# A change to a kernel

A Trainium2 kernel in raw Bass. Each change is traced through the code before it is run; then its result is given, and at the end why.

## The inputs

From the reference program:

~~~python
D_MODEL = 1024
BATCH = 1
SEQ = 256
DEPTH = 2
NSA_HEADS = 8
NSA_KV_HEADS = 2
HEAD_DIM = 64
HPG = NSA_HEADS // NSA_KV_HEADS
CMP_LEN = 32
CMP_STRIDE = 16
CMP_HIDDEN = 256
SEL_LEN = 64
N_SEL = 16
WINDOW = 512
Q_BLOCK = 128
NSA_WIDTH = NSA_HEADS * HEAD_DIM
CONV_CH = D_MODEL // 2
CONV_WIDTH = 31
Q_COLS = NSA_WIDTH
KV_COLS = 3 * 2 * NSA_KV_HEADS * HEAD_DIM
GATE_COLS = 3 * NSA_HEADS
IN0_COLS = Q_COLS + KV_COLS + GATE_COLS + 2 * CONV_CH
MIX0_WIDTH = NSA_WIDTH + CONV_CH
GMLP_WIDTH = D_MODEL
GMLP_GROUPS = 8
GMLP_CHUNK = 128
DENSE_FF = 2816
N_EXPERTS = 8
TOP_K = 2
EXPERT_FF = 3584
MOE_BLOCK = 256
EPS = 1e-6
N_EVEN = (DEPTH + 1) // 2
N_ODD = DEPTH // 2
kernel_name = 'hybrid_nsa_conformer_gmlp_moe'
_drawn_inputs = setup_inputs
def setup_inputs(seed: int = 0) -> dict:
    key = jax.random.key(seed)
    keys = jax.random.split(key, 32)
    D = D_MODEL
    NE = N_EVEN
    NO = N_ODD
    def nrm(i, shape, scale):
        return jax.random.normal(keys[i], shape, jnp.float32) * scale
    return {
        'x': nrm(0, (BATCH, SEQ, D), 1.0),
        'norm_mix_pre': 1.0 + nrm(1, (DEPTH, D), 0.02),
        'norm_mix_post': 1.0 + nrm(2, (DEPTH, D), 0.02),
        'norm_ffn_pre': 1.0 + nrm(3, (DEPTH, D), 0.02),
        'norm_ffn_post': 1.0 + nrm(4, (DEPTH, D), 0.02),
        'nsa_conv_w_in': nrm(5, (NE, D, IN0_COLS), D ** -0.5),
        'cmp_pe': nrm(6, (NE, 2, CMP_LEN, HEAD_DIM), 0.1),
        'cmp_w1': nrm(7, (NE, 2, CMP_LEN * HEAD_DIM, CMP_HIDDEN), (CMP_LEN * HEAD_DIM) ** -0.5),
        'cmp_b1': nrm(8, (NE, 2, CMP_HIDDEN), 0.01),
        'cmp_w2': nrm(9, (NE, 2, CMP_HIDDEN, HEAD_DIM), CMP_HIDDEN ** -0.5),
        'cmp_b2': nrm(10, (NE, 2, HEAD_DIM), 0.01),
        'conv_w': nrm(11, (NE, CONV_WIDTH, 1, CONV_CH), CONV_WIDTH ** -0.5),
        'conv_b': nrm(12, (NE, CONV_CH), 0.01),
        'conv_ln_g': 1.0 + nrm(13, (NE, CONV_CH), 0.02),
        'conv_ln_b': nrm(14, (NE, CONV_CH), 0.01),
        'nsa_conv_w_out': nrm(15, (NE, MIX0_WIDTH, D), MIX0_WIDTH ** -0.5),
        'ffn_w_gate': nrm(16, (NE, D, DENSE_FF), D ** -0.5),
        'ffn_w_up': nrm(17, (NE, D, DENSE_FF), D ** -0.5),
        'ffn_w_down': nrm(18, (NE, DENSE_FF, D), DENSE_FF ** -0.5),
        'gmlp_w_in': nrm(19, (NO, D, 2 * GMLP_WIDTH), D ** -0.5),
        'gmlp_ln_g': 1.0 + nrm(20, (NO, GMLP_WIDTH), 0.02),
        'gmlp_ln_b': nrm(21, (NO, GMLP_WIDTH), 0.01),
        'gmlp_w_s': nrm(22, (NO, GMLP_GROUPS, GMLP_CHUNK, GMLP_CHUNK), GMLP_CHUNK ** -0.5),
        'gmlp_b_s': 1.0 + nrm(23, (NO, GMLP_GROUPS, GMLP_CHUNK), 0.01),
        'gmlp_w_out': nrm(24, (NO, GMLP_WIDTH, D), GMLP_WIDTH ** -0.5),
        'moe_w_router': nrm(25, (NO, D, N_EXPERTS), D ** -0.5),
        'moe_w_gate': nrm(26, (NO, N_EXPERTS, D, EXPERT_FF), D ** -0.5),
        'moe_w_up': nrm(27, (NO, N_EXPERTS, D, EXPERT_FF), D ** -0.5),
        'moe_w_down': nrm(28, (NO, N_EXPERTS, EXPERT_FF, D), EXPERT_FF ** -0.5),
    }
def setup_inputs(seed=0):
    import zlib
    import numpy as np
    out = dict(_drawn_inputs(seed))
    spreads = {}
    factors = {'cmp_b1': 8.0,
     'cmp_b2': 2.83,
     'gmlp_ln_g': 64.0,
     'gmlp_ln_b': 190.096,
     'gmlp_b_s': 64.0,
     'conv_ln_b': 3.02}
    for name, (base, spread) in spreads.items():
        noise = np.random.default_rng([zlib.crc32(name.encode()), seed]).standard_normal(out[name].shape)
        drawn = base * np.exp(spread * noise) if base else spread * noise
        out[name] = __import__('jax').numpy.asarray(drawn.astype(out[name].dtype))
    for name, factor in factors.items():
        out[name] = (out[name] * factor).astype(out[name].dtype)
    return out
~~~

## The kernel

This version passes the check below. Parts that the changes do not touch are left out, as marked.

~~~python
from contextlib import ExitStack
import concourse.bass as bass
from concourse import mybir
F32 = mybir.dt.float32
F32R = mybir.dt.float32r
I32 = mybir.dt.int32
ALU = mybir.AluOpType
ACT = mybir.ActivationFunctionType
AX = mybir.AxisListType
P = 128
T = 2
S = T * P
D = 1024
KC = D // P
HEADS, KV_HEADS, HD = 8, 2, 64
# ... lines 16 to 18 left out
GATES = 3 * HEADS
CONV_CH, CONV_W = 512, 31
CC = CONV_CH // P
CMP_LEN, CMP_STRIDE, CMP_HID = 32, 16, 256
# ... lines 23 to 25 left out
FFN_BLOCKS = FF // 256
GM = 1024
NE = 8
# ... lines 29 to 40 left out
U_FFN = 17
U_GM = U_FFN + 3 * FFN_BLOCKS
U_GMO = U_GM + 8
U_MOE = U_GMO + 4
# ... lines 45 to 48 left out
V_MIX, V_FFN, V_CB, V_CG, V_CLB, V_B1, V_PE, V_BS, V_B2K = 0, 16, 32, 36, 40, 44, 48, 80, 88
V_ROWS = 89
# ... lines 51 to 67 left out
    before = 0 if s >= RING1 else raw_count(max(k for k in range(U_MOE) if k % RING1 == s))
    return before + 16 * (m // RING2 + 1)
def program(nc, x, norm_mix_pre, norm_mix_post, norm_ffn_pre, norm_ffn_post, nsa_conv_w_in, cmp_pe,
# ... lines 71 to 74 left out
    with ctx:
        def sb(name, shape, dt=F32):
            return ctx.enter_context(nc.sbuf_tensor(name, shape, dt))
        def sem(name):
            return ctx.enter_context(nc.semaphore(name))
# ... lines 80 to 84 left out
        gpost = sb("gpost", [P, D])
# ... lines 86 to 88 left out
        ident = sb("ident", [P, P])
        vec = sb("vec", [P, V_ROWS])
        st = sb("st", [P, 80])
        neg_half = sb("neg_half", [P, 2])
        flag = sb("flag", [P, 2 * NE + 1], I32)
        ps = ctx.enter_context(nc.psum_tensor("ps", [P, 8, 512], F32))
        uT_h = ra[:, 0:2048].rearrange("p (c t) -> p c t", c=KC)
        uT_l = ra[:, 2048:4096].rearrange("p (c t) -> p c t", c=KC)
# ... lines 97 to 125 left out
        atmp = take(S)
# ... lines 127 to 136 left out
        z1 = area[:, 0:2048].rearrange("p (t n) -> p t n", t=T)
        z2 = area[:, 2048:4096].rearrange("p (t n) -> p t n", t=T)
        ws = area[:, 4096:5120].rearrange("p (g s) -> p g s", g=8)
        wsT = area[:, 5120:6144].rearrange("p (g s) -> p g s", g=8)
        ln_g = area[:, 6144:7168]
        ln_b = area[:, 7168:8192]
        sg, hbuf = area[:, 8192:8704], area[:, 8704:9216]
        iota, tri, ones = area[:, 6144:6400], area[:, 6400:6528], area[:, 6528:6656]
        sel01 = area[:, 7168:7680].rearrange("p (t j) -> p t j", t=T)
# ... lines 146 to 151 stand in the diff
        def y_part(part, i, q):
            if i:
                return ht[:, part, 512 * q:512 * q + 512]
            return ra[:, 2048 * part + 1024 + 512 * q:2048 * part + 1536 + 512 * q]
        raw_in = [sem(f"raw_in{i}") for i in range(SLOTS)]
        hi_done, lo_done, unit_used = sem("hi_done"), sem("lo_done"), sem("unit_used")
        x_in, vec_in, small_in, post_in, gm_in = sem("x_in"), sem("vec_in"), sem("small_in"), sem("post_in"), sem("gm_in")
        router_in, stored = sem("router_in"), sem("stored")
        consts, vec_ps, vec_sb = sem("consts"), sem("vec_ps"), sem("vec_sb")
        ss_done, xn_done, xT_ps = sem("ss_done"), sem("xn_done"), sem("xT_ps")
# ... lines 162 to 168 stand in the diff
        kv_ps, kc_sb, vc_sb = sem("kv_ps"), sem("kc_sb"), sem("vc_sb")
        sc_ps, sc_sb, ex_sb, pc_sb = sem("sc_ps"), sem("sc_sb"), sem("ex_sb"), sem("pc_sb")
        pcT_ps, pcT_sb, oc_ps, oc_sb = sem("pcT_ps"), sem("pcT_sb"), sem("oc_ps"), sem("oc_sb")
        s_ps, s_sb, p_sb, pT_ps = sem("s_ps"), sem("s_sb"), sem("p_sb"), sem("pT_ps")
        pT_sbA, pT_sbV, o_ps, o_sb = sem("pT_sbA"), sem("pT_sbV"), sem("o_ps"), sem("o_sb")
        conv_pool, conv_vec = sem("conv_pool"), sem("conv_vec")
        cn_ps, cn_sb, cnT_ps, y2_sb = sem("cn_ps"), sem("cn_sb"), sem("cnT_ps"), sem("y2_sb")
        oT_ps, mh_done, ml_done = sem("oT_ps"), sem("mh_done"), sem("ml_done")
        pss_done, tile0_ps = sem("pss_done"), sem("tile0_ps")
        sg_done, h_done, hT_ps, hh_done, hl_done = (
            sem("sg_done"), sem("h_done"), sem("hT_ps"), sem("hh_done"), sem("hl_done"))
# ... lines 180 to 185 stand in the diff
        pt_ps, pt_sb = sem("pt_ps"), sem("pt_sb")
        msg_done, mh_ok, mhT_ps, mhh_done, mhl_done = (
            sem("msg_done"), sem("mh_ok"), sem("mhT_ps"), sem("mhh_done"), sem("mhl_done"))
        yh_done = [sem(f"yh_done{q}") for q in range(2)]
        comb_ps = [sem(f"comb_ps{k}") for k in range(2 * T)]
        yl_done, acc_done = sem("yl_done"), sem("acc_done")
        act_chain, dve_chain, pool_chain = sem("act_chain"), sem("dve_chain"), sem("pool_chain")
        class Chain:
            def __init__(self, eng, s):
                self.eng, self.sem, self.n, self.more = eng, s, 0, 0
            def link(self, ins):
                ins.then_inc(self.sem, 1)
                self.n += 1
                self.wait()
            def add(self, ins):
                ins.then_inc(self.sem, 1)
                self.n += 1
            def wait(self):
                self.eng.wait_ge(self.sem, self.n + self.more)
# ... lines 205 to 208 left out
        def _(sp):
# ... lines 210 to 219 left out
            for r, src in rows:
                sp.dma_start(vec_rows[r:r + src.shape[0], :], src).then_inc(vec_in, 16)
# ... lines 222 to 225 left out
            def load(k, parts, it=0):
                if k >= RING1:
                    sp.wait_ge(lo_done, k - RING1 + 1 + 9 * it)
                for dst, src in parts:
                    sp.dma_start(dst, src).then_inc(raw_in[raw_slot(k)], 16)
# ... lines 231 to 246 left out
            def load_gu(k, half, b, it=0):
                dst = raw[:, raw_slot(k), :].rearrange("p (c u n) -> p c u n", c=4, u=2)
# ... lines 249 to 268 left out
            for j in range(8):
                cb = (j // 2 + 2) % 4
# ... lines 271 to 277 left out
            def load_pair(it):
                m = 0
                def one(e, w, c0, n, col0, cols):
                    nonlocal m
                    sp.wait_ge(lo_done, U_MOE + m - RING2 + 1 + 2 * MOE_UNITS * it)
                    src = w[bass.ds(e, 1), :, c0:c0 + n, col0:col0 + cols].rearrange("o p c n -> (o p) c n")
# ... lines 284 to 305 left out
        def _(pool):
# ... lines 307 to 339 left out
            for cc in (3,):
# ... lines 341 to 344 left out
                for j in range(1, CONV_W):
# ... lines 346 to 349 left out
                    g.tensor_tensor(yT[:, cc, :], yT[:, cc, :], ptmp, ALU.add).then_inc(pool_chain, 1)
# ... lines 351 to 359 left out
            pool.wait_ge(ws_in, 16)
# ... lines 361 to 364 left out
            pool.wait_ge(gyT_ps, 4)
# ... lines 366 to 376 left out
        def _(act):
            a = nc.scalar
            ch = Chain(act, act_chain)
            def split_hi(k, it=0):
# ... lines 381 to 383 left out
                a.activation(w_hi[:, k % PARTS, :], raw[:, raw_slot(k), :], ACT.Copy).then_inc(hi_done, 1)
            def moe_hi(m, it):
                act.wait_ge(raw_in[moe_slot(m)], moe_count(m) + 16 * (2 * MOE_UNITS // RING2) * it)
                act.wait_ge(unit_used, U_MOE + m - PARTS + 1 + 2 * MOE_UNITS * it)
                a.activation(w_hi[:, (U_MOE + m) % PARTS, :], raw[:, moe_slot(m), :], ACT.Copy).then_inc(hi_done, 1)
            w2 = cmp_w2[0].rearrange("k (h p) n -> k p h n", p=P)
            for h in range(2):
                act.dma_start(w2k[:, :, h * HD:h * HD + HD], w2[0]).then_inc(small_in, 16)
            act.dma_start(w2v[:, :, :], w2[1]).then_inc(small_in, 16)
            act.dma_start(wgate.rearrange("p (c n) -> p c n", c=KC),
                          nsa_conv_w_in[0].rearrange("(c p) n -> p c n", p=P)[:, :, QC + KVC:QC + KVC + GATES]
# ... lines 395 to 401 stand in the diff
                    else:
                        act.wait_ge(x_new, 2 * (n - 1) + t + 1)
                    a.activation(xn[:, t, :], xres[:, t, :], ACT.Square,
                                 accum_out=st[:, t:t + 1]).then_inc(ss_done, 1)
# ... lines 406 to 411 stand in the diff
                    if c % 2 == 0:
                        act.wait_ge(xT_ps, 4 * n + c // 2 + 1)
                    ins = a.activation(uT_h[:, c, :], ps[:, c // 2, (c % 2) * S:(c % 2) * S + S], ACT.Copy,
# ... lines 415 to 421 stand in the diff
                            act.wait_ge(tile0_ps, n + 1)
                        else:
                            act.wait_ge(unit_used, used)
                        a.activation(xn[:, t, :].rearrange("p (h n) -> p h n", h=2), ps[:, 2 * t:2 * t + 2, :],
                                     ACT.Square, accum_out=st[:, 4 + t:5 + t]).then_inc(pss_done, 1)
# ... lines 427 to 435 stand in the diff
            for k in range(4):
                split_hi(k)
            act.wait_ge(unit_used, 2)
            a.activation(yT[:, 0:2, :], ps[:, 5, :].rearrange("p (c t) -> p c t", c=2), ACT.Sigmoid).then_inc(glu_sig, 1)
            split_hi(4)
            split_hi(5)
            act.wait_ge(unit_used, 4)
            a.activation(yT[:, 2:4, :], ps[:, 7, :].rearrange("p (c t) -> p c t", c=2), ACT.Sigmoid).then_inc(glu_sig, 1)
            split_hi(6)
            act.wait_ge(unit_used, U_CMP_IN + 1)
            a.activation(ktmp[:, 0:2, :], ps[:, 2, :].rearrange("p (k t) -> p k t", k=2),
                         ACT.Copy).then_inc(proj_sb, 1)
            split_hi(7)
            for u in range(2):
                act.wait_ge(unit_used, U_Q + u + 1)
                a.activation(qT[:, 2 * u:2 * u + 2, :],
                             ps[:, u, :].rearrange("p (c t) -> p c t", c=2),
                             ACT.Copy, scale=float(HD) ** -0.5).then_inc(proj_sb, 1)
                split_hi(8 + u)
            for u in range(2):
                act.wait_ge(unit_used, U_SLC + u + 1)
                a.activation(ktmp[:, 2 + u, :], ps[:, (3, 7)[u], 0:S], ACT.Copy).then_inc(proj_sb, 1)
                a.activation(vv[u][:, :, :], ps[:, (5, 2)[u], 0:256].rearrange("p (t n) -> p t n", t=T),
                             ACT.Copy).then_inc(proj_sb, 1)
# ... lines 460 to 472 stand in the diff
                a.activation(hnat[0:NG, kv, :], ps[0:NG, HIDDEN[kv], 0:CMP_HID], ACT.Copy).then_inc(hn_sb, 1)
                split_hi(13 + kv)
            for kv in range(2):
                act.wait_ge(hcT_ps, kv + 1)
                for h in range(2):
                    b1 = V_B1 + 2 * kv + h
                    a.activation(hc[:, kv, h, :], ps[:, (2, 6)[kv], h * NG:h * NG + NG], ACT.Gelu_apprx_tanh,
                                 bias=vec[:, b1:b1 + 1]).then_inc(hc_sb, 1)
            split_hi(15)
            act.wait_ge(kv_ps, 1)
            a.activation(kcT[:, :], ps[:, 5, 0:NG], ACT.Identity, bias=vec[:, V_B2K:V_B2K + 1]).then_inc(kc_sb, 1)
            act.wait_ge(sc_sb, 1)
            a.activation(prob[:, 0:240], prob[:, 0:240], ACT.Exp).then_inc(ex_sb, 1)
            for b in range(4):
                act.wait_ge(pcT_ps, b + 1)
                a.activation(pcT[0:NCMP, 4 * b:4 * b + 4, :], ps[0:NCMP, 4 + b, :].rearrange("p (q t) -> p q t", q=4),
                             ACT.Copy).then_inc(pcT_sb, 1)
            for m in range(8):
# ... lines 491 to 498 left out
                a.activation(probT[:, 0:512], ps[:, 4, :], ACT.Copy).then_inc(pT_sbA, 1)
            for b in range(2):
                act.wait_ge(oT_ps, b + 1)
                a.activation(uT_h[:, 2 * b:2 * b + 2, :], ps[:, 4 + b, :].rearrange("p (c t) -> p c t", c=2),
                             ACT.Copy).then_inc(mh_done, 1)
            for t in range(2):
                act.wait_ge(cnT_ps, t + 1)
                for cc in (2 * t, 2 * t + 1):
                    a.activation(y2[:, cc, :], ps[:, 6 + t, (cc % 2) * S:(cc % 2) * S + S], ACT.Silu,
                                 bias=vec[:, V_CLB + cc:V_CLB + cc + 1],
                                 scale=vec[:, V_CG + cc:V_CG + cc + 1]).then_inc(act_chain, 1)
                    ch.n += 1
                ch.wait()
                a.activation(uT_h[:, 4 + 2 * t:6 + 2 * t, :], y2[:, 2 * t:2 * t + 2, :], ACT.Copy).then_inc(mh_done, 1)
# ... lines 513 to 520 stand in the diff
            def ffn_hT(b):
                act.wait_ge(hT_ps, b + 1)
                a.activation(ht[:, 0, 0:512], ps[:, 6, :], ACT.Copy).then_inc(hh_done, 1)
            split_hi(20)
            act.wait_ge(unit_used, 19)
            ffn_silu(0)
# ... lines 527 to 532 left out
                split_hi(k0 + 4, it)
                ffn_hT(b)
            ffn_block(1, 19)
            with act.Fori(0, 2) as it:
                for j in range(3):
                    ffn_block(it * 3 + (2 + j), U_FFN + 5 + 3 * j, it)
# ... lines 539 to 549 stand in the diff
                if cb == 0:
                    for b in range(2):
                        act.wait_ge(wsT_ps, b + 1)
                        a.activation(wsT[:, 4 * b:4 * b + 4, :], ps[:, b, :].rearrange("p (g t) -> p g t", g=4),
                                     ACT.Copy).then_inc(wsT_sb, 1)
                act.wait_ge(unit_used, k + 2)
                z = z2 if cb < 2 else z1
                for t in range(T):
                    a.activation(z[:, t, (cb % 2) * 512:(cb % 2) * 512 + 512], ps[:, 4 + 2 * (cb % 2) + t, :],
                                 ACT.Gelu_apprx_tanh).then_inc(z_sb, 1)
                if cb < 3:
                    split_hi(k + 4)
            for b in range(4):
                act.wait_ge(gyT_ps, b + 1)
                a.activation(uT_h[:, 2 * b:2 * b + 2, :], ps[:, 4 + b, :].rearrange("p (c t) -> p c t", c=2),
# ... lines 565 to 576 stand in the diff
                act.wait_ge(unit_used, U_MOE + MOE_UNITS * (e + 1))
                for i in range(nt):
                    for q in range(2):
                        ins = a.activation(y_part(0, i, q), ps[:, 2 * i + q, :], ACT.Copy)
                        if i == nt - 1:
                            ins.then_inc(yh_done[q], 1)
            def gather_hi(e, nt):
                gf = V_FFN + KC
# ... lines 585 to 588 left out
                for c in range(KC):
# ... lines 590 to 594 left out
            def blocks(e, j, it, nt):
                act.wait_ge(pt_ps, e + 1)
                a.activation(pt01[:, 0:nt, :], ps[:, 4, 0:nt * S].rearrange("p (i t) -> p i t", i=nt),
                             ACT.Copy).then_inc(pt_sb, 1)
                m0 = MOE_UNITS * j
                def silu(b):
                    g_b = 3 if b == 0 else 6 * b + 1
                    act.wait_ge(unit_used, U_MOE + g_b + 1 + MOE_UNITS * e)
# ... lines 603 to 622 left out
            with act.Fori(0, NE // 2) as it:
                for j in range(2):
# ... lines 625 to 627 left out
                    act.wait_ge(routed, 1)
                    last = act.value_load(flag[0:1, bass.ds(e + NE, 1)], min_val=0, max_val=2)
# ... lines 630 to 636 left out
                            moe_hi(MOE_UNITS * j + 2, it)
                            blocks(e, j, it, nt)
            last = act.value_load(flag[0:1, 2 * NE:2 * NE + 1], min_val=0, max_val=2)
            for nt in (1, 2):
                with act.If(last == nt):
# ... lines 642 to 648 stand in the diff
            ch = Chain(dve, dve_chain)
            link = ch.link
            rs_n = [0]
            def split_lo(k, it=0):
                dve.wait_ge(hi_done, k + 1 + 9 * it)
                v.tensor_tensor(w_lo[:, k % PARTS, :], raw[:, raw_slot(k), :],
                                w_hi[:, k % PARTS, :].bitcast(F32), ALU.subtract).then_inc(lo_done, 1)
            def moe_lo(m, it):
                dve.wait_ge(hi_done, U_MOE + m + 1 + 2 * MOE_UNITS * it)
                s = (U_MOE + m) % PARTS
                v.tensor_tensor(w_lo[:, s, :], raw[:, moe_slot(m), :], w_hi[:, s, :].bitcast(F32),
                                ALU.subtract).then_inc(lo_done, 1)
            def rsqrt(dst, src, scale):
                v.tensor_scalar(dst, src, scale, EPS, ALU.mult, ALU.add).then_inc(rs_in, 1)
                rs_n[0] += 1
                dve.wait_ge(rs_out, rs_n[0])
            def pre_norm(n, k=None):
                for t in range(T):
                    dve.wait_ge(ss_done, 2 * n + t + 1)
                    rsqrt(st[:, 2 + t:3 + t], st[:, t:t + 1], 1.0 / D)
                    v.tensor_scalar(xn[:, t, :], xres[:, t, :], st[:, 2 + t:3 + t], None, ALU.mult).then_inc(xn_done, 1)
                if k is not None:
                    split_lo(k)
                g0 = (V_MIX, V_FFN)[n % 2] + KC * (n // 2)
                for c in range(KC):
                    if c % 2 == 0:
                        dve.wait_ge(uh_done, 4 * n + c // 2 + 1)
                    ins = v.scalar_tensor_tensor(out=uT_l[:, c, :], in0=ps[:, c // 2, (c % 2) * S:(c % 2) * S + S],
                                                 scalar=vec[:, g0 + c:g0 + c + 1], in1=uT_h[:, c, :].bitcast(F32),
                                                 op0=ALU.mult, op1=ALU.subtract)
                    if c % 2:
                        ins.then_inc(ul_done, 1)
            def post_norm(n):
                dve.wait_ge(post_in, 16 * (n + 1))
                for t in range(T):
                    dve.wait_ge(pss_done, 2 * n + t + 1)
                    rsqrt(st[:, 6 + t:7 + t], st[:, 4 + t:5 + t], 1.0 / D)
                    if n < 3:
                        src = ps[:, 2 * t:2 * t + 2, :]
                        dst = xn[:, t, :].rearrange("p (h n) -> p h n", h=2)
                        g = gpost[:, :].rearrange("p (h n) -> p h n", h=2)
                    else:
                        src, dst, g = acc[:, t, :], xn[:, t, :], gpost[:, :]
                    link(v.scalar_tensor_tensor(out=dst, in0=src, scalar=st[:, 6 + t:7 + t],
                                                in1=g, op0=ALU.mult, op1=ALU.mult))
                    v.tensor_tensor(xres[:, t, :], xres[:, t, :], xn[:, t, :], ALU.add).then_inc(x_new, 1)
# ... lines 695 to 706 left out
            def conv_steps(lo, hi):
                for s_ in range(lo, hi):
# ... lines 709 to 711 left out
                    for cc, j in ((0, s_), (1, s_), (2, s_ - LATE)):
# ... lines 713 to 718 left out
                        else:
                            ins = v.scalar_tensor_tensor(out=yT[:, cc, :], in0=cT[:, cc, j:j + S], scalar=w,
                                                         in1=yT[:, cc, :], op0=ALU.mult, op1=ALU.add)
                        ch.add(ins)
            def compressor_input():
                dve.wait_ge(dup_ps, 1)
                for kv in range(2):
                    for g in range(2):
                        for r in range(2):
                            pr = slice(HD * r, HD * r + HD)
                            src = ps[pr, (4, 6)[kv], g * S:g * S + S].rearrange("p (m i) -> p m i", i=CMP_STRIDE)
                            for h in range(2):
                                dst = xcmp[pr, kv, 8 * h:8 * h + 8, g, :]
# ... lines 732 to 833 left out
            for m in range(8):
# ... lines 835 to 837 left out
                if m == 6:
                    ch.wait()
                    v.tensor_copy(st[:, 61:62], yT[:, 2, 0:1]).then_inc(conv_vec, 1)
                att_out(m)
            for b in range(2):
                dve.wait_ge(mh_done, 1 + b)
                v.tensor_tensor(uT_l[:, 2 * b:2 * b + 2, :], ps[:, 4 + b, :].rearrange("p (c t) -> p c t", c=2),
                                uT_h[:, 2 * b:2 * b + 2, :].bitcast(F32), ALU.subtract).then_inc(ml_done, 1)
            for t in range(T):
# ... lines 847 to 851 left out
                v.tensor_scalar(cn[:, t, :], ps[:, 6 + t, :], st[:, o + 6:o + 7], st[:, o + 7:o + 8],
                                ALU.subtract, ALU.mult).then_inc(cn_sb, 1)
            for t in range(2):
                dve.wait_ge(mh_done, t + 3)
                v.tensor_tensor(uT_l[:, 4 + 2 * t:6 + 2 * t, :], y2[:, 2 * t:2 * t + 2, :],
                                uT_h[:, 4 + 2 * t:6 + 2 * t, :].bitcast(F32), ALU.subtract).then_inc(ml_done, 1)
# ... lines 858 to 862 left out
            def ffn_h(b):
                for t in range(T):
                    dve.wait_ge(sg_done, 2 * b + (t + 1))
                    v.tensor_tensor(hbuf[:, t * 256:t * 256 + 256], sg[:, t * 256:t * 256 + 256],
                                    ps[:, 4 + t, 256:512], ALU.mult).then_inc(h_done, 1)
            def ffn_hT(b):
                dve.wait_ge(hh_done, b + 1)
                v.tensor_tensor(ht[:, 1, 0:512], ps[:, 6, :], ht[:, 0, 0:512].bitcast(F32), ALU.subtract).then_inc(hl_done, 1)
# ... lines 871 to 880 left out
            with dve.Fori(0, 2) as it:
                for j in range(3):
                    ffn_block(it * 3 + (2 + j), U_FFN + 5 + 3 * j, it)
            for b in range(8, FFN_BLOCKS):
                ffn_block(b, 16 + 3 * b)
# ... lines 886 to 896 stand in the diff
                    for t in range(T):
                        for h in range(2):
                            ch.add(v.bn_stats(st[:, 44 + 6 * h:50 + 6 * h], z2[:, t, h * 512:h * 512 + 512]))
# ... lines 900 to 919 stand in the diff
                                uT_h[:, 2 * b:2 * b + 2, :].bitcast(F32), ALU.subtract).then_inc(gl_done, 1)
            split_lo(60)
            split_lo(61)
            post_norm(2)
            pre_norm(3)
            dve.wait_ge(wr_hi, 1)
            v.tensor_tensor(ht[:, 1, 0:KC * NE], gpost[:, 512:576], ht[:, 0, 0:KC * NE].bitcast(F32),
                            ALU.subtract).then_inc(wr_lo, 1)
            def small(i):
                return rt[:, 16 * i:16 * i + 16].rearrange("p (t e) -> p t e", t=T)
            lg, eq, mk1, mk2, io8, mm, _, mr, pos, cnt = (small(i) for i in range(10))
            col = rt[:, 160:176]
# ... lines 932 to 941 stand in the diff
                link(v.tensor_tensor(eq, eq, io8, ALU.mult))
                link(v.tensor_reduce(idx, eq, AX.X, ALU.min))
                link(v.tensor_tensor(mk, io8, over(idx), ALU.is_equal))
            top(col[:, 0:2], col[:, 4:6], mk1)
            link(v.scalar_tensor_tensor(out=lg, in0=mk1, scalar=-3e38, in1=lg, op0=ALU.mult, op1=ALU.add))
            top(col[:, 2:4], col[:, 4:6], mk2)
            v.tensor_tensor(st[:, 40:42], col[:, 2:4], col[:, 0:2], ALU.subtract).then_inc(ex_in, 1)
            link(v.tensor_tensor(mm, mk1, mk2, ALU.add))
            link(v.tensor_tensor(mr, mm, over(st[:, 2:4]), ALU.mult))
            v.tensor_copy(eq, mm).then_inc(m_done, 1)
            dve.wait_ge(ex_out, 1)
            link(v.tensor_scalar(col[:, 0:2], st[:, 42:44], 1.0, None, ALU.add))
            link(v.reciprocal(col[:, 0:2], col[:, 0:2]))
            link(v.tensor_tensor(col[:, 2:4], col[:, 0:2], st[:, 42:44], ALU.mult))
            link(v.tensor_tensor(mk1, mk1, over(col[:, 0:2]), ALU.mult))
            link(v.tensor_tensor(mk2, mk2, over(col[:, 2:4]), ALU.mult))
            link(v.memset(w_out, 0.0))
            link(v.tensor_tensor(w_out[:, :, 1:NE + 1], mk1, mk2, ALU.add))
            dve.wait_ge(pos_ps, 1)
            link(v.tensor_copy(pos, ps[:, 5, 0:T * NE].rearrange("p (t e) -> p t e", t=T)))
            two, last = cnt[:, 0, :], rt[:, 176:176 + NE + 1]
            link(v.tensor_scalar(two, ps[:, 5, T * NE:(T + 1) * NE], float(ONE_TILE), None, ALU.is_gt))
            link(v.memset(last, 0.0))
# ... lines 965 to 971 stand in the diff
                        ins = v.tensor_scalar(dst[:, t, 0:nt * P], iota[:, 0:nt * P], pos[:, t, bass.ds(e, 1)],
                                              m[:, t, bass.ds(e, 1)], ALU.is_equal, ALU.mult)
                ins.then_inc(sel_done, 1)
            def y_lo(e, nt):
                for i in range(nt):
                    for q in range(2):
                        if i == 0:
                            dve.wait_ge(yh_done[q], e + 1)
                        ins = v.tensor_tensor(y_part(1, i, q), ps[:, 2 * i + q, :],
                                              y_part(0, i, q).bitcast(F32), ALU.subtract)
                        if i == nt - 1:
                            ins.then_inc(yl_done, 1)
            def gather_lo(e, nt):
                gf, w = V_FFN + KC, nt * P
                for c in range(KC):
# ... lines 987 to 989 left out
                    ins = v.scalar_tensor_tensor(
# ... lines 991 to 994 left out
            def add_out(e):
                for t in range(T):
                    for q in range(2):
                        dve.wait_ge(comb_ps[2 * t + q], e + 1)
                        a_ = acc[:, t, q * 512:q * 512 + 512]
                        v.scalar_tensor_tensor(out=a_, in0=ps[:, (2, 0)[t] + q, :], scalar=w_out[:, t, bass.ds(e + 1, 1)],
                                               in1=a_, op0=ALU.mult, op1=ALU.add).then_inc(acc_done, 1)
            def blocks(e, j, it, nt):
                m0 = MOE_UNITS * j
                def h(b):
                    dve.wait_ge(msg_done, MOE_BLOCKS * e + (b + 1))
                    for i in range(nt):
                        ins = v.tensor_tensor(eh[:, i, :], esg[:, i, :], ps[:, 5 + 2 * i, :], ALU.mult)
                    ins.then_inc(mh_ok, 1)
                def hT(b):
                    dve.wait_ge(mhh_done, MOE_BLOCKS * e + (b + 1))
                    for i in range(nt):
                        ins = v.tensor_tensor(ht[:, 1, 512 * i:512 * i + 512], ps[:, 4 + 2 * i, :],
# ... lines 1013 to 1058 left out
        def _(pe):
            t_ = nc.tensor
            def mm3(dst, lh, ll, rh, rl, start, stop):
                t_.matmul(dst, lh, rh, start=start, stop=False)
                t_.matmul(dst, lh, rl, start=False, stop=False)
                return t_.matmul(dst, ll, rh, start=False, stop=stop)
# ... lines 1065 to 1070 left out
            def pre_norm(n):
                for t in range(T):
                    pe.wait_ge(xn_done, 2 * n + t + 1)
                    for c in range(KC):
                        last = t_.transpose(ps[:, c // 2, (c % 2) * S + t * P:(c % 2) * S + t * P + P],
                                            xn[:, t, c * P:c * P + P], ident[:, :])
                        if t == T - 1 and c % 2:
                            last.then_inc(xT_ps, 1)
# ... lines 1079 to 1090 left out
            def out_proj(k0, j0, j1):
                for j in range(j0, j1):
                    h, l = views(k0 + j, 2)
                    def mm(kk, t):
                        c = 2 * j + kk
                        for q in range(2):
                            last = mm3(ps[:, 2 * t + q, :], uT_h[:, c, t * P:t * P + P], uT_l[:, c, t * P:t * P + P],
                                       h[:, kk, q * 512:q * 512 + 512], l[:, kk, q * 512:q * 512 + 512],
                                       c == 0, c == KC - 1)
                        return last
                    by_tile(mm, j == 3)
# ... lines 1102 to 1104 left out
            t_.transpose(ps[:, 7, P:P + CC * CONV_W], cw_rows[0:CC * CONV_W, :],
                         ident[0:CC * CONV_W, 0:CC * CONV_W]).then_inc(vec_ps, 1)
# ... lines 1107 to 1112 left out
            def rows_proj(dst, t, wh, wl):
                for c in range(KC):
                    last = mm3(dst, uT_h[:, c, t * P:t * P + P], uT_l[:, c, t * P:t * P + P],
                               wh(c), wl(c), c == 0, c == KC - 1)
                return last
# ... lines 1118 to 1138 left out
            pe.wait_ge(proj_sb, 1)
# ... lines 1140 to 1142 left out
            for u in range(2):
# ... lines 1144 to 1146 left out
                cols_proj(ps[:, (3, 7)[u], 0:S], h, l, 0)
                for t in range(T):
                    last = rows_proj(ps[:, (5, 2)[u], t * P:t * P + P], t,
                                     lambda c: h[:, c, P:2 * P], lambda c: l[:, c, P:2 * P])
                last.then_inc(unit_used, 1)
# ... lines 1152 to 1164 stand in the diff
                h, l = views(U_CW1 + j, 8)
                for c in range(8):
                    cx = 8 * (j % 2) + c
                    last = mm3(ps[0:NG, HIDDEN[kv], 0:CMP_HID], xc_h[:, kv, cx, :], xc_l[:, kv, cx, :],
                               h[:, c, :], l[:, c, :], cx == 0, cx == 15)
                last.then_inc(unit_used, 1)
            for kv in range(2):
                pe.wait_ge(hn_sb, kv + 1)
                if kv == 1:
                    pe.wait_ge(proj_sb, 9)
                for hh in range(2):
                    last = t_.transpose(ps[:, (2, 6)[kv], hh * NG:hh * NG + NG], hnat[0:NG, kv, hh * P:hh * P + P],
# ... lines 1177 to 1189 left out
            pe.wait_ge(proj_sb, 10)
# ... lines 1191 to 1332 left out
            pe.wait_ge(x_new, 4)
            pre_norm(2)
# ... lines 1335 to 1338 left out
            pe.wait_ge(ws_masked, 1)
            for g in range(8):
                last = t_.transpose(ps[:, g // 4, (g % 4) * P:(g % 4) * P + P], ws[:, g, :], ident[:, :])
                if g % 4 == 3:
                    last.then_inc(wsT_ps, 1)
# ... lines 1344 to 1376 stand in the diff
            mk = rt[:, 80:96].rearrange("p (t e) -> p t e", t=T)
            t_.matmul(ps[:, 5, 0:NE], tri[:, :], mk[:, 0, :], start=True, stop=True)
            t_.matmul(ps[:, 5, NE:2 * NE], tri[:, :], mk[:, 1, :], start=True, stop=False)
            t_.matmul(ps[:, 5, NE:2 * NE], ones[:, :], mk[:, 0, :], start=False, stop=True)
            t_.matmul(ps[:, 5, 2 * NE:3 * NE], ones[:, :], mk[:, 0, :], start=True, stop=False)
            t_.matmul(ps[:, 5, 2 * NE:3 * NE], ones[:, :], mk[:, 1, :], start=False, stop=True).then_inc(pos_ps, 1)
            def gather(e, nt):
                w = nt * P
                pe.wait_ge(sel_done, e + 1)
                for c in range(KC):
# ... lines 1387 to 1402 left out
            def blocks(e, j, it, nt):
# ... lines 1404 to 1410 left out
                def moe_unit(m, c):
                    m += MOE_UNITS * j
                    pe.wait_ge(lo_done, U_MOE + m + 1 + 2 * MOE_UNITS * it)
# ... lines 1414 to 1494 left out
~~~

## The check

Each version is built for the chip and then run in the instruction-level simulator with its race detector on. The run must end, and the outputs must be finite and agree with the reference within bounds. A version can fail by a data race, a semaphore race, a deadlock, NaN or inf, wrong values, a read of memory that it has not written, or a refusal by the build. The simulator fills memory that was never written with NaN and refuses most reads of bytes that still belong to an earlier tile.

## Change 1, to the kernel above

~~~diff
--- before.py
+++ after.py
@@ -146,6 +146,7 @@
         selr = area[:, 7680:8192].rearrange("p (t j) -> p t j", t=T)
         esg = area[:, 8192:9216].rearrange("p (i n) -> p i n", i=2)
         eh = area[:, 9216:10240].rearrange("p (i n) -> p i n", i=2)
+        lgT = eh[:, 0, 0:S]
         router = gpost[:, 512:576].rearrange("p (c e) -> p c e", c=KC)
         rt = gpost[:, 576:1024]
         acc = xn
@@ -162,7 +163,7 @@
         uh_done, ul_done, x_new = sem("uh_done"), sem("ul_done"), sem("x_new")
         ws_in, route_consts = sem("ws_in"), sem("route_consts")
         dup_ps, rs_in, rs_out = sem("dup_ps"), sem("rs_in"), sem("rs_out")
-        wg_hi, wg_lo, gates_ps = sem("wg_hi"), sem("wg_lo"), sem("gates_ps")
+        wg_hi, wg_lo, gates_ps, gT_sb = sem("wg_hi"), sem("wg_lo"), sem("gates_ps"), sem("gT_sb")
         proj_sb, xcmp_sb, glu_sig, glu_sb = sem("proj_sb"), sem("xcmp_sb"), sem("glu_sig"), sem("glu_sb")
         xch_done, xcl_done, hc_sb = sem("xch_done"), sem("xcl_done"), sem("hc_sb")
         hn_sb, hcT_ps = sem("hn_sb"), sem("hcT_ps")
@@ -180,6 +181,7 @@
         ws_masked, wsT_ps, wsT_sb, z_sb = sem("ws_masked"), sem("wsT_ps"), sem("wsT_sb"), sem("z_sb")
         z2_done, mixed_ps, gy_done, gyT_ps = sem("z2_done"), sem("mixed_ps"), sem("gy_done"), sem("gyT_ps")
         gh_done, gl_done = sem("gh_done"), sem("gl_done")
+        lgT_sb = sem("lgT_sb")
         wr_hi, wr_lo, lg_ps, ex_in, ex_out = sem("wr_hi"), sem("wr_lo"), sem("lg_ps"), sem("ex_in"), sem("ex_out")
         m_done, pos_ps, routed = sem("m_done"), sem("pos_ps"), sem("routed")
         sel_done, gath_ps, xgh_done, xgl_done = sem("sel_done"), sem("gath_ps"), sem("xgh_done"), sem("xgl_done")
@@ -395,7 +397,7 @@
                           ).then_inc(small_in, 16)
             act.dma_start(b2v[0:NCMP, :], cmp_b2[0, 1:2, :].partition_broadcast(NCMP)).then_inc(small_in, 16)
             act.dma_start(gpost[:, :], norm_mix_post[0:1, :].partition_broadcast(P)).then_inc(post_in, 16)
-            def pre_norm(n, k=None):
+            def pre_norm(n, k=None, loads=()):
                 for t in range(T):
                     if n == 0:
                         act.wait_ge(x_in, 16)
@@ -406,6 +408,8 @@
                 g0 = (V_MIX, V_FFN)[n % 2] + KC * (n // 2)
                 if n == 0:
                     act.wait_ge(vec_sb, 1)
+                for dst, src, s_ in loads:
+                    act.dma_start(dst, src).then_inc(s_, 16)
                 if k is not None:
                     split_hi(k)
                 for c in range(KC):
@@ -415,7 +419,7 @@
                                        scale=vec[:, g0 + c:g0 + c + 1])
                     if c % 2:
                         ins.then_inc(uh_done, 1)
-            def post_norm(n, nxt, used=None):
+            def post_norm(n, used=None):
                 for t in range(T):
                     if n < 3:
                         if t == 0:
@@ -427,9 +431,6 @@
                     else:
                         a.activation(ra[:, t * D:(t + 1) * D], acc[:, t, :],
                                      ACT.Square, accum_out=st[:, 4 + t:5 + t]).then_inc(pss_done, 1)
-                if nxt is not None:
-                    act.wait_ge(x_new, 2 * n + 2)
-                    act.dma_start(gpost[:, :], nxt.partition_broadcast(P)).then_inc(post_in, 16)
             pre_norm(0)
             act.wait_ge(small_in, 16 * SMALL_LOADS)
             a.activation(ht[:, 0, 0:KC * GATES], wgate, ACT.Copy).then_inc(wg_hi, 1)
@@ -460,13 +461,15 @@
                 split_hi(10 + u)
             act.wait_ge(xcmp_sb, 1)
             act.wait_ge(gates_ps, 1)
+            a.activation(atmp[0:GATES, :], ps[0:GATES, 0, 0:S], ACT.Sigmoid).then_inc(gT_sb, 1)
             a.activation(ra[:, 0:960], probT[:, 0:960], ACT.Copy).then_inc(xch_done, 1)
             act.wait_ge(dup_ps, 2)
             for u in range(2):
                 a.activation(kT[u][:, :, :], ps[:, (4, 6)[u], :].rearrange("p (g t) -> p g t", g=2),
                              ACT.Copy).then_inc(proj_sb, 1)
+            act.wait_ge(gates_ps, 2)
             a.activation(gates[:, :, :], ps[:, 0, 0:T * GATES].rearrange("p (t n) -> p t n", t=T),
-                         ACT.Sigmoid).then_inc(proj_sb, 1)
+                         ACT.Copy).then_inc(proj_sb, 1)
             split_hi(12)
             for kv in range(2):
                 act.wait_ge(unit_used, U_CW1 + 2 * kv + 2)
@@ -513,8 +516,8 @@
             split_hi(16)
             split_hi(17)
             split_hi(18)
-            post_norm(0, norm_ffn_post[0:1, :], U_FFN)
-            pre_norm(1, 19)
+            post_norm(0, U_FFN)
+            pre_norm(1, 19, [(gpost[:, :], norm_ffn_post[0:1, :].partition_broadcast(P), post_in)])
             def ffn_silu(b):
                 for t in range(T):
                     a.activation(sg[:, t * 256:t * 256 + 256], ps[:, 4 + t, 0:256], ACT.Silu).then_inc(sg_done, 1)
@@ -539,11 +542,11 @@
             for b in range(8, FFN_BLOCKS):
                 ffn_block(b, 16 + 3 * b)
             split_hi(51)
-            post_norm(1, norm_mix_post[1:2, :], U_GM)
-            act.dma_start(ws[:, :, :], gmlp_w_s[0].rearrange("g t s -> t g s")).then_inc(ws_in, 16)
-            act.dma_start(ln_g, gmlp_ln_g.partition_broadcast(P)).then_inc(gm_in, 16)
-            act.dma_start(ln_b, gmlp_ln_b.partition_broadcast(P)).then_inc(gm_in, 16)
-            pre_norm(2, 52)
+            post_norm(1, U_GM)
+            pre_norm(2, 52, [(ws[:, :, :], gmlp_w_s[0].rearrange("g t s -> t g s"), ws_in),
+                             (gpost[:, :], norm_mix_post[1:2, :].partition_broadcast(P), post_in),
+                             (ln_g, gmlp_ln_g.partition_broadcast(P), gm_in),
+                             (ln_b, gmlp_ln_b.partition_broadcast(P), gm_in)])
             for cb in range(4):
                 k = U_GM + 2 * cb
                 split_hi(k + 3)
@@ -565,12 +568,12 @@
                              ACT.Copy).then_inc(gh_done, 1)
             split_hi(60)
             split_hi(61)
-            post_norm(2, None, U_MOE)
-            act.wait_ge(x_new, 6)
-            act.dma_start(router, moe_w_router[0].rearrange("(c p) e -> p c e", p=P)).then_inc(router_in, 16)
-            pre_norm(3)
+            post_norm(2, U_MOE)
+            pre_norm(3, None, [(router, moe_w_router[0].rearrange("(c p) e -> p c e", p=P), router_in)])
             act.wait_ge(router_in, 16)
             a.activation(ht[:, 0, 0:KC * NE], gpost[:, 512:576], ACT.Copy).then_inc(wr_hi, 1)
+            act.wait_ge(lg_ps, 1)
+            a.activation(lgT[0:NE, :], ps[0:NE, 4, 0:S], ACT.Copy).then_inc(lgT_sb, 1)
             act.wait_ge(ex_in, 1)
             a.activation(st[:, 42:44], st[:, 40:42], ACT.Exp).then_inc(ex_out, 1)
             def y_hi(e, nt):
@@ -642,7 +645,7 @@
                     y_hi(NE - 1, nt)
             act.wait_ge(ex_in, 2)
             act.dma_start(gpost[:, :], norm_ffn_post[1:2, :].partition_broadcast(P)).then_inc(post_in, 16)
-            post_norm(3, None)
+            post_norm(3)
         @block.vector
         def _(dve):
             v = nc.vector
@@ -886,11 +889,23 @@
             split_lo(51)
             post_norm(1)
             pre_norm(2, 52)
+            def gate_z(h):
+                dve.wait_ge(z_sb, 6 + 2 * h)
+                for t in range(T):
+                    dve.wait_ge(mixed_ps, 2 * t + h + 1)
+                    for g in range(4 * h, 4 * h + 4):
+                        last = v.scalar_tensor_tensor(
+                            out=z1[:, t, g * P:g * P + P], in0=ps[:, 2 * t + h, (g % 4) * P:(g % 4) * P + P],
+                            scalar=vec[:, V_BS + g:V_BS + g + 1], in1=z1[:, t, g * P:g * P + P],
+                            op0=ALU.add, op1=ALU.mult)
+                    last.then_inc(gy_done, 1)
             for cb in range(4):
                 k = U_GM + 2 * cb
                 split_lo(k + 3)
                 if cb < 3:
                     split_lo(k + 4)
+                if cb >= 2:
+                    gate_z(cb - 2)
                 if cb == 1:
                     dve.wait_ge(gm_in, 32)
                     dve.wait_ge(z_sb, 4)
@@ -900,20 +915,10 @@
                         ch.wait()
                         link(v.bn_aggr(st[:, 56:58], st[:, 44:56].rearrange("p (h s) -> p h s", h=2)))
                         rsqrt(st[:, 57:58], st[:, 57:58], 1.0)
-                        link(v.tensor_scalar(z2[:, t, :], z2[:, t, :], st[:, 56:57], st[:, 57:58],
-                                             ALU.subtract, ALU.mult))
-                        link(v.tensor_tensor(z2[:, t, :], z2[:, t, :], ln_g, ALU.mult))
-                        v.tensor_tensor(z2[:, t, :], z2[:, t, :], ln_b, ALU.add).then_inc(z2_done, 1)
-            for t in range(T):
-                for h in range(2):
-                    dve.wait_ge(mixed_ps, 2 * t + h + 1)
-                    dve.wait_ge(z_sb, 8)
-                    for g in range(4 * h, 4 * h + 4):
-                        last = v.scalar_tensor_tensor(
-                            out=z1[:, t, g * P:g * P + P], in0=ps[:, 2 * t + h, (g % 4) * P:(g % 4) * P + P],
-                            scalar=vec[:, V_BS + g:V_BS + g + 1], in1=z1[:, t, g * P:g * P + P],
-                            op0=ALU.add, op1=ALU.mult)
-                    last.then_inc(gy_done, 1)
+                        link(v.scalar_tensor_tensor(out=z2[:, t, :], in0=z2[:, t, :], scalar=st[:, 56:57],
+                                                    in1=ln_g, op0=ALU.subtract, op1=ALU.mult))
+                        v.scalar_tensor_tensor(out=z2[:, t, :], in0=z2[:, t, :], scalar=st[:, 57:58],
+                                               in1=ln_b, op0=ALU.mult, op1=ALU.add).then_inc(z2_done, 1)
             for b in range(4):
                 dve.wait_ge(gh_done, b + 1)
                 v.tensor_tensor(uT_l[:, 2 * b:2 * b + 2, :], ps[:, 4 + b, :].rearrange("p (c t) -> p c t", c=2),
@@ -932,10 +937,12 @@
             w_out = rt[:, 192:210].rearrange("p (t e) -> p t e", t=T)
             def over(c):
                 return c.unsqueeze(2).to_broadcast([P, T, NE])
+            v.memset(acc[:, :, :], 0.0).then_inc(dve_chain, 1)
+            ch.n += 1
             dve.wait_ge(route_consts, 3)
             link(v.tensor_scalar(io8, iota[:, 0:NE].unsqueeze(1).to_broadcast([P, T, NE]), float(-NE), None, ALU.add))
-            dve.wait_ge(lg_ps, 1)
-            link(v.tensor_copy(lg, ps[:, 4, 0:T * NE].rearrange("p (t e) -> p t e", t=T)))
+            dve.wait_ge(lg_ps, 2)
+            link(v.tensor_copy(lg, ps[:, 6, 0:T * NE].rearrange("p (t e) -> p t e", t=T)))
             def top(mx, idx, mk):
                 link(v.tensor_reduce(mx, lg, AX.X, ALU.max))
                 link(v.tensor_tensor(eq, lg, over(mx), ALU.is_equal))
@@ -965,7 +972,6 @@
             link(v.tensor_scalar(last[:, 1:NE + 1], two, 1.0, None, ALU.add))
             link(v.tensor_copy(flag[:, 0:NE], two))
             v.tensor_copy(flag[:, NE:2 * NE + 1], last).then_inc(routed, 1)
-            link(v.memset(acc[:, :, :], 0.0))
             def select(e, nt):
                 for dst, m in ((selr, mr), (sel01, mm)):
                     for t in range(T):
@@ -1152,13 +1158,18 @@
             pe.wait_ge(wg_lo, 1)
             pe.wait_ge(proj_sb, 2)
             gh, gl = (ht[:, i, 0:KC * GATES].rearrange("p (c n) -> p c n", c=KC) for i in range(2))
-            for t in range(T):
-                last = rows_proj(ps[:, 0, t * GATES:t * GATES + GATES], t, lambda c: gh[:, c, :], lambda c: gl[:, c, :])
+            for c in range(KC):
+                last = mm3(ps[0:GATES, 0, 0:S], gh[:, c, :], gl[:, c, :], uT_h[:, c, :], uT_l[:, c, :], c == 0, c == KC - 1)
             last.then_inc(gates_ps, 1)
             pe.wait_ge(proj_sb, 7)
             pe.wait_ge(xcmp_sb, 1)
             to_both(ps[:, 4, :], 2)
             to_both(ps[:, 6, :], 3).then_inc(dup_ps, 1)
+            pe.wait_ge(gT_sb, 1)
+            for t in range(T):
+                last = t_.transpose(ps[:, 0, t * GATES:t * GATES + GATES], atmp[0:GATES, t * P:t * P + P],
+                                    ident[0:GATES, 0:GATES])
+            last.then_inc(gates_ps, 1)
             pe.wait_ge(xcl_done, 1)
             for j in range(4):
                 kv = j // 2
@@ -1344,33 +1355,40 @@
             for cb in range(1, 4):
                 if cb >= 2:
                     pe.wait_ge(z_sb, 2 * (cb - 1))
+                if cb == 3:
+                    pe.wait_ge(wsT_sb, 2)
+                    for t in range(T):
+                        pe.wait_ge(z2_done, t + 1)
+                        for g in range(8):
+                            last = t_.matmul(ps[:, 2 * t + g // 4, (g % 4) * P:(g % 4) * P + P], wsT[:, g, :],
+                                             z2[:, t, g * P:g * P + P], start=True, stop=True)
+                            if g % 4 == 3:
+                                last.then_inc(mixed_ps, 1)
                 for a in range(2):
                     z_in(cb, a)
-            pe.wait_ge(wsT_sb, 2)
-            for t in range(T):
-                pe.wait_ge(z2_done, t + 1)
-                for g in range(8):
-                    last = t_.matmul(ps[:, 2 * t + g // 4, (g % 4) * P:(g % 4) * P + P], wsT[:, g, :],
-                                     z2[:, t, g * P:g * P + P], start=True, stop=True)
-                    if g % 4 == 3:
-                        last.then_inc(mixed_ps, 1)
-            pe.wait_ge(gy_done, 4)
-            pe.wait_ge(z_sb, 8)
-            for c in range(8):
-                for t in range(T):
-                    last = t_.transpose(ps[:, 4 + c // 2, (c % 2) * S + t * P:(c % 2) * S + t * P + P],
-                                        z1[:, t, c * P:c * P + P], ident[:, :])
-                if c % 2:
-                    last.then_inc(gyT_ps, 1)
+            for h in range(2):
+                pe.wait_ge(gy_done, 2 * h + 2)
+                for c in range(4 * h, 4 * h + 4):
+                    for t in range(T):
+                        last = t_.transpose(ps[:, 4 + c // 2, (c % 2) * S + t * P:(c % 2) * S + t * P + P],
+                                            z1[:, t, c * P:c * P + P], ident[:, :])
+                    if c % 2:
+                        last.then_inc(gyT_ps, 1)
+            pe.wait_ge(gl_done, 2)
+            out_proj(U_GMO, 0, 2)
             pe.wait_ge(gl_done, 4)
-            out_proj(U_GMO, 0, 4)
+            out_proj(U_GMO, 2, 4)
             pe.wait_ge(x_new, 6)
             pre_norm(3)
             pe.wait_ge(ul_done, 16)
             pe.wait_ge(wr_lo, 1)
             rh, rl = (ht[:, i, 0:KC * NE].rearrange("p (c n) -> p c n", c=KC) for i in range(2))
+            for c in range(KC):
+                last = mm3(ps[0:NE, 4, 0:S], rh[:, c, :], rl[:, c, :], uT_h[:, c, :], uT_l[:, c, :], c == 0, c == KC - 1)
+            last.then_inc(lg_ps, 1)
+            pe.wait_ge(lgT_sb, 1)
             for t in range(T):
-                last = rows_proj(ps[:, 4, t * NE:t * NE + NE], t, lambda c: rh[:, c, :], lambda c: rl[:, c, :])
+                last = t_.transpose(ps[:, 6, t * NE:t * NE + NE], lgT[0:NE, t * P:t * P + P], ident[0:NE, 0:NE])
             last.then_inc(lg_ps, 1)
             pe.wait_ge(m_done, 1)
             pe.wait_ge(route_consts, 3)
~~~

### Trace

**1. The diff, hunk by hunk.**
- `lgT = eh[:, 0, 0:S]`: a new name for area columns 9216:9472.
- Semaphores `gT_sb` and `lgT_sb` are added.
- ACT `pre_norm` gains `loads`; `post_norm` loses `nxt` with its `x_new` wait and gpost DMA.
- ACT gates: Sigmoid from `ps[0:GATES, 0, 0:S]` to `atmp`, then a Copy of bank 0 after `gates_ps` 2.
- The gpost, ws, ln_g, ln_b and router DMAs move into `pre_norm(1)`, `(2)` and `(3)`.
- ACT copies bank 4 into `lgT` after `lg_ps` 1.
- DVE: `gate_z(h)` runs inside the cb loop; the layer norm is fused to two instructions; the acc memset moves before routing; logits come from bank 6.
- PE: gates and logits are computed transposed and then transposed back; mixing moves before `z_in(3)`; the gy transposes and `out_proj` are split in halves.

**2. Moved DMAs.** Can gpost be overwritten while DVE still reads it? The removed wait was `x_new` 2n+2. In `pre_norm(n)`, t=1 waits `2 * (n - 1) + t + 1` = 2n: 2, 4 and 6 for n = 1, 2, 3, the same values as after post_norm 0, 1, 2. The loads stand after that loop. The x_new increment follows the linked multiply that read gpost. `post_in` rises 16, 32, 48, one transfer at a time, since each load follows a `post_norm` that waited for the previous one. `gm_in` has two DMAs, and DVE waits for the full 32. The router load goes to gpost 512:576 after x_new 6, and `router_in` 16 is still awaited.

**3. Gates, order of waits.** PE finishes 24 matmuls and raises `gates_ps` to 1. ACT writes atmp, raises `gT_sb`, copies to `ra`, waits `dup_ps` 2, copies kT (proj_sb 8 and 9), then waits `gates_ps` 2. PE meanwhile waits proj_sb 7 (1+2+4, already given by ACT), does `to_both`, raises dup_ps, then waits gT_sb 1, which ACT gave without needing dup_ps 2. No cycle. proj_sb reaches 10 as before.

Does the copy into `ra[:, 0:960]`, which lies over uT_h, meet matmuls still reading it? It follows `gates_ps` 1, raised by the last of them.

**4. Gates, shapes and bank 0.** Stationary `gh[:, c, :]` is 128 by 24, moving uT_h 128 by 256, output 24 partitions by 256 columns, within a bank. Start is at c == 0, so bits are cleared for the quadrant. Bank 0 earlier held q unit 0; `proj_sb` 2 orders that read. The transpose reads atmp 24 by 128 with a 24 by 24 identity and writes 128 by 24 at columns 0 and 24. ACT's read of bank 0 ended before gT_sb, and its second read follows gates_ps 2. ACT writes partitions 0:24 of atmp and PE reads only those. Other users of atmp are in lines left out.

**5. GMLP on PE, by hand.** FFN_BLOCKS is 11 (2816/256), so U_GM = 50 and U_GMO = 58. z_in(2) uses units 54 and 55, z_in(3) units 56 and 57. Mixing needs wsT_sb 2 and z2_done 1 and 2.
- DVE cb=0 splits 53 and 54; cb=1 splits 55 and 56, then waits gm_in and z_sb 4 and does the norm.
- split_lo(56) needs ACT's split_hi(56), done after the cb=1 gelu, which waits unit_used 54, given by z_in(1).
- PE z_in(2) has its two units before the norm.

So z2_done does not depend on anything behind it in PE's order.

**6. GMLP on DVE.** At cb=2 DVE splits 57 and 58. split_hi(58) follows ACT's gelu of cb=2, which waits unit_used 56, given by z_in(2). Then `gate_z(0)` waits z_sb 6 and mixed_ps 1 and 3, which PE gives before z_in(3). At cb=3 it splits 59, and `gate_z(1)` waits z_sb 8, which needs unit_used 58 from z_in(3); those units, 56 and 57, were already split. The loop closes without a deadlock. split_lo(60) and (61) still come after gl_done, as ACT's 60 and 61 follow its gh loop.

**7. Data of gate_z.** h=0 uses z1 columns 0:512, written by cb=2 (z_sb 5 and 6). h=1 uses 512:1024, from cb=3 (7 and 8). mixed_ps counts t0 low, t0 high, t1 low, t1 high, so 2t+h+1 gives 1, 3, then 2, 4. Banks read are 0 and 2, then 1 and 3. PE may write another of these banks or 4 to 7 meanwhile, never the bank being read.

**8. Transposes and out_proj.** The wait `z_sb` 8 was removed. h=0 writes banks 4 and 5, last read by ACT's cb=2 gelu; gy_done 2 follows DVE's z_sb 6. h=1 writes 6 and 7 after gy_done 4, behind z_sb 8. uT_h is overwritten by ACT after gyT_ps 1, later in PE's order than z_in(3). `out_proj(U_GMO, 0, 2)` reads chunks 0 to 3, covered by gl_done 2; it writes banks 0 to 3 after gy_done 4, when every gate read ended. The start and stop tests use c, so the split does not restart a sum. Pool's rewriting of ln_g as iota follows gyT_ps 4.

**9. Fused norm.** (z−mean)·g, then ·rstd + b, equals the old result. New hazard: the last instruction of t=0 now reads st[57] and raises only z2_done, while t=1's bn_aggr writes st[56:58]. Is that ordered? Between them, `ch.wait()` awaits two later bn_stats. The Trainium skill's PSUM page says the VectorE queue is strict FIFO, and gate_z itself lets one increment on the last of four instructions cover the others. The read is therefore over. The first fused instruction is linked before the second reads z2.

**10. Early memset of acc.** acc is xn. PE reads xn in pre_norm(3); DVE's own pre_norm(3) has waited uh_done 16, reached through ACT from xT_ps 16, PE's last transpose. Did the gather need xn afterwards? The old memset also preceded select(0), on which gather waits through sel_done, so it could not. The chain count rises by one for the one removed, and the next link waits for it.

**11. Logits.** Bank 4 was last read by gh and gl; PE is past gl_done 4 and ul_done 16. Output is 8 by 256, ACT copies it to lgT, PE transposes 8 by 128 blocks to bank 6 columns 0:16, DVE waits lg_ps 2 and reads the same columns. Area 9216:9472 lies past hbuf's end at 9216. The later eh write by DVE follows lg_ps 2. ACT waits lg_ps 1 before ex_in, and neither depends on the other backwards. fp32 operands on ACT and PE are legal here.

**12. Weighing.** No fault was followed to a failure. The riskiest new accesses are the Sigmoid into atmp, whose allocation and other users are unseen, and the early half of the transposes, closed by `pe.wait_ge(gy_done, 2 * h + 2)`. The forecast is that the check is passed.

Verdict before the run: it passes the check (chance of passing: 87 in 100).

### Result

The version failed with a data race.

~~~text
RaceCondition: Single-core race (core 0)
READ(flag) without proper synchronization with prior op WRITE(flag) which is DVE instruction #437, but this READ is only synchronized with DVE instructions through #436.
Prior Instruction I-3683 : DVE TensorCopy wait:S[dve_chain]>=198 out=[dt.int32@flag_set+8:[[17, 128], [1, 9]]] in=[dt.float32@gpost_set+752:[[1024, 128], [1, 9]]]  update:S[routed]++1
Current Instruction I-3711 : DVE TensorLoad out=[R[DVE_tmp_load_flag_3704]] in=[dt.int32@flag_set:R[DVE_tmp_3709][[17, 1], [1, 1]], dt.int32@flag_set:R[DVE_tpb_base_hi][[17, 1], [1, 1]]] 
~~~

## Trying a fix

The prior write is I-3683, DVE instruction #437: `v.tensor_copy(flag[:, NE:2 * NE + 1], last).then_inc(routed, 1)`; its offset +8 and nine elements match. The read is I-3711, DVE's own TensorLoad of `flag`, synchronized only through #436. #437's wait, `dve_chain` >= 198, covers earlier linked instructions, not #437 itself. Before the change `link(v.memset(acc[:, :, :], 0.0))` followed: waiting for that later DVE instruction also covered the copy. Removing it from there set off the race; step 10 checked the chain count and `acc`, not this cover. The load's source line is left out, likely a `value_load`. A repair must make DVE wait for #437 before it loads what #437 wrote. `routed` is its increment, so waiting on it keeps the early memset and every chain count.

~~~diff
--- before.py
+++ after.py
@@ -973,4 +973,5 @@
             link(v.tensor_copy(flag[:, 0:NE], two))
             v.tensor_copy(flag[:, NE:2 * NE + 1], last).then_inc(routed, 1)
+            dve.wait_ge(routed, 1)
             def select(e, nt):
                 for dst, m in ((selr, mr), (sel01, mm)):
~~~

DVE now waits for the completion of the copy itself before it loads `flag`, and the earlier copy is already linked. No increment is added, so `dve_chain` and the waits on `routed` elsewhere keep their counts; the copy depends on nothing behind the new wait, so no deadlock follows. The remaining risk is a later race in the expert loop that this failure hid, over `acc` or the area of `lgT`; both appear ordered by the printed waits. Chance of passing: 90 in 100.

The patched version passed the check.

The run confirms that the missing wait was the only fault the check still found; the patched version was not run on a chip. The patch cures the fault: DVE waits for the copy's own increment. It gives up only the overlap of that copy with DVE's next instructions; the early memset stays. A wait directly before DVE's load would also do. Naming a `value_load` was a guess at left-out lines, marked as likely.

## Why change 1 failed

A same-engine read after write needs a wait that covers the write, or an explicit drain between them: the Trainium skill's "VectorE: DVE Perf Modes" says that the engine's own order does not make such a read safe, and its PSUM page says the sequencer waits for dispatch, not completion. That a register load counts as such a read is what the race message shows. `Chain.link` on the old memset gave that wait. On a chip (not run) a stale flag is likely possible; if the index lies at NE or above, a wrong tile count could follow.

The trace in hindsight. Step 10 stopped short at "The chain count rises by one for the one removed, and the next link waits for it." That sentence is true, but the step only balanced the counter and asked who needs `acc`, but never asked what the deleted line's wait protected. The printed code shows that `link` ends in `self.wait()`, and ACT's `act.wait_ge(routed, 1)` before its `value_load` shows what a reader of `flag` needs.

Step 9 holds: it did not rest on queue order alone, since `ch.wait()` awaits two bn_stats that come after the read of `st[:, 57:58]`, and the patched version keeps those lines. The second copy into `flag` had no such wait between it and the load. Step 12 named two riskiest accesses and missed the removed wait.

To carry over. When an instruction wrapped in a wait-after helper is moved or deleted, list the unlinked instructions just before its old place and check that each later same-engine reader of what they wrote, register loads included, still has a wait or an explicit drain covering them.
